# A change to a kernel

A Trainium2 kernel in Tile for eight cores. Each change is traced through the code before it is run; then its result is given, and at the end why.

## The inputs

From the reference program:

~~~python
D_MODEL = 1024
BATCH = 1
SEQ = 256
DEPTH = 2
DEC_BATCH = 1
DEC_SEQ = 512
PAST_LEN = 128
N_MIXERS = 2
N_LAYERS_A = (DEPTH + 1) // 2
N_LAYERS_B = DEPTH // 2
MIX_WIDTH = 3 * D_MODEL // 4
GROUP_DIM = 64
N_GROUPS = MIX_WIDTH // GROUP_DIM
CHUNK = 128
N_MEM = 256
XATTN_WIDTH = D_MODEL // 4
XATTN_HEADS = 4
XATTN_HEAD_DIM = XATTN_WIDTH // XATTN_HEADS
HYENA_ORDER = 2
FILTER_EMB = 33
FILTER_BANDS = (FILTER_EMB - 1) // 2
FILTER_HIDDEN = 64
D_FF = 2816
NORM_EPS = 1e-6
LN_EPS = 1e-5
DECAY_TARGET = 1e-2
FAST_DECAY_PCT = 0.3
SLOW_DECAY_PCT = 1.5
kernel_name = "hybrid_gmlp_hyena_encoder"
~~~

The reference program's inputs, by name, type and shape, before any split over the cores:

~~~text
x_prompt: bfloat16 [1, 256, 1024]
x_sample: bfloat16 [1, 512, 1024]
mem_prompt: bfloat16 [1, 256, 1024]
mem_sample: bfloat16 [1, 256, 1024]
norm_mix_pre: bfloat16 [2, 1024]
norm_mix_post: bfloat16 [2, 1024]
norm_ffn_pre: bfloat16 [2, 1024]
norm_ffn_post: bfloat16 [2, 1024]
norm_mem: bfloat16 [2, 1024]
a_w_in: bfloat16 [1, 1024, 1792]
a_ln_g: bfloat16 [1, 768]
a_ln_b: bfloat16 [1, 768]
a_w_s: bfloat16 [1, 12, 128, 128]
a_b_s: bfloat16 [1, 12, 128]
b_w_in: bfloat16 [1, 1024, 2560]
b_sconv_w: bfloat16 [1, 3, 2304]
b_sconv_b: bfloat16 [1, 2304]
b_filt_w1: bfloat16 [1, 33, 64]
b_filt_b1: bfloat16 [1, 64]
b_filt_w2: bfloat16 [1, 64, 64]
b_filt_b2: bfloat16 [1, 64]
b_filt_w3: bfloat16 [1, 64, 3072]
b_filt_freq: bfloat16 [1, 64]
b_filt_bias: bfloat16 [1, 2, 768]
xattn_w_kv: bfloat16 [2, 1024, 512]
w_out: bfloat16 [2, 1024, 1024]
ffn_w_up: bfloat16 [2, 1024, 5632]
ffn_conv_w: bfloat16 [2, 3, 2816]
ffn_conv_b: bfloat16 [2, 2816]
ffn_w_down: bfloat16 [2, 2816, 1024]
~~~

## The kernel

This version passes the check below. Parts that the changes do not touch are left out, as marked.

~~~python
import math
import numpy as np
import ml_dtypes
import concourse.bass as bass
from concourse import mybir
BF = mybir.dt.bfloat16
F32 = mybir.dt.float32
I32 = mybir.dt.int32
ACT = mybir.ActivationFunctionType
ALU = mybir.AluOpType
AX = mybir.AxisListType
G8 = [list(range(8))]
C8 = ("core_a", "core_b", "hbm")
def input_shard_spec():
    return {
        "x_prompt": (None, C8, None),
        "x_sample": (None, C8, None),
        "mem_prompt": (None, C8, None),
        "mem_sample": (None, C8, None),
        "ffn_w_down": (None, C8, None),
        "ffn_conv_w": (None, None, C8),
        "ffn_conv_b": (None, C8),
        "b_filt_bias": (None, None, C8),
    }
class Seq:
    def __init__(self, name, length, out):
        self.n = name
        self.L = length
        self.m = length // 8
        self.nt = length // 128
        self.out = out
        self.units = [Unit(self, i) for i in range(self.m // 32)]
class Unit:
    def __init__(self, seq, i):
        self.q = seq
        self.i = i
        self.n = f"{seq.n}{i}"
        self.off = 32 * i
def host_tables():
    t = np.arange(512)
    ang = np.pi * np.outer(t, t) / 512.0
    C = np.cos(ang)
    S = np.sin(ang)
    alt = (-1.0) ** t
    def tiles(a):
        return a.reshape(-1, 128, a.shape[1]).transpose(1, 0, 2).reshape(128, -1)
    SA = S[:, 0:128].copy()
# ... lines 48 to 50 left out
    IB = S[0:128, :].copy()
# ... lines 52 to 91 left out
def kernel(tc, ins, outs):
    with tc.sbuf_pool(name="sb", bufs=1) as sb, tc.psum_pool(name="ps", bufs=8) as ps:
        et = mybir.EngineType
        with tc.manual_schedule(engines={et.PE, et.Activation, et.DVE, et.SP, et.Pool}):
            Kern(tc, ins, outs, sb, ps).run()
HOP = 0.2
class Task:
    def __init__(self, gen, prio, t):
        self.gen, self.prio, self.t, self.done, self.req, self.eng = gen, prio, t, False, None, None
class Flag:
    def __init__(self, marks, name):
        self.marks, self.name = marks, name
    @property
    def done(self):
        return self.name in self.marks
    @property
    def t(self):
        return self.marks[self.name]
class Order:
    def __init__(self):
        self.free, self.tasks, self.now, self.cur, self.table = {}, [], 0.0, None, None
    def spawn(self, gen, prio=None, t=None):
        if prio is None:
            prio = self.cur.prio
        k = Task(gen, prio, self.now if t is None else t)
        self.tasks.append(k)
        prev = self.cur
        self.advance(k)
        self.cur = prev
        return k
    def advance(self, k):
        self.cur = k
        try:
            k.req = next(k.gen)
        except StopIteration:
            k.done = True
            self.tasks.remove(k)
    def switch(self, req):
        return 1.3 if len(req) > 3 and req[3] != self.table else 0.0
# ... lines 131 to 157 left out
class Kern:
    def __init__(self, tc, ins, outs, sb, ps):
        self.tc, self.nc, self.ins, self.outs, self.sb, self.ps = tc, tc.nc, ins, outs, sb, ps
        self.ld_after = None
        self.S = Seq("s", 512, 1)
        self.P = Seq("p", 256, 0)
    def T(self, shape, dt, name, bufs=None, tag=None):
        kw = {} if bufs is None else {"bufs": bufs}
        if tag is not None:
            kw["tag"] = tag
        return self.sb.tile(shape, dt, name=name, **kw)
    def bank(self):
        return self.ps.tile([128, 512], F32, name="bank", tag="bank")
    def ld(self, out, in_, **kw):
        d = self.nc.sync.dma_start(out=out, in_=in_, **kw)
        if self.ld_after is not None:
            self.tc.add_manual_dep(d.ins, self.ld_after.ins.name, mybir.DependencyInfo(
                mybir.DependencyClass.Sync, mybir.DependencyReason.DATA), reason="keep the DMA queues free")
            self.ld_after = None
        return d
    def load_consts(self):
        nc, ins = self.nc, self.ins
# ... lines 180 to 187 left out
        S, P = self.S, self.P
# ... lines 189 to 210 left out
    def ldg(self, nm):
        tag = {"norm_mix_pre": "Zs", "norm_mix_post": "t1s", "norm_ffn_pre": "t2s", "norm_ffn_post": "Ys"}.get(nm)
        self.graw[nm] = self.T([4, 2, 256], BF, "graw_" + nm, tag=tag)
        self.ld(self.graw[nm][:], self.ins[nm].rearrange("l (q c) -> q l c", q=4))
    def gain(self, nm, l):
        yield "pe", .15
        pt = self.bank()
        self.nc.tensor.matmul(pt[:, 0:256], self.spread, self.graw[nm][:, l, :], start=True, stop=True)
        yield "A", .35
        t = self.T([128, 256], BF, f"g_{nm}{l}")
        self.nc.scalar.copy(t[:], pt[:, 0:256])
        self.gp[nm, l] = t
    def gains(self):
        for l in range(2):
            for nm in ("norm_mix_post", "norm_ffn_pre", "norm_ffn_post") + (("norm_mix_pre",) if l else ()):
                yield from self.gain(nm, l)
    def load_rows(self):
        ins, R = self.ins, self.rows
# ... lines 229 to 231 left out
        self.ld(R[8:11, :].rearrange("t (s c) -> t s c", s=3)[:, :, 0:96],
                ins["b_sconv_w"][0].rearrange("t (s c) -> t s c", s=3)[:, :, bass.ds(self.pid * 96, 96)])
        self.ld(R[11:12, :].rearrange("t (s c) -> t s c", s=3)[:, :, 0:96],
                ins["b_sconv_b"].rearrange("t (s c) -> t s c", s=3)[:, :, bass.ds(self.pid * 96, 96)])
        self.ld(R[12:14, 0:96], ins["b_filt_bias"][0])
        for c, nm in enumerate(("a_ln_g", "a_ln_b")):
            for (o, n, base) in ((0, 64, 0), (64, 32, 512)):
                self.ld(R[14 + c:15 + c, o:o + n], ins[nm][0:1, bass.ds(self.pid * n + base, n)])
    def columns(self):
        yield "pe", .2
        pt = self.bank()
        for j in range(3):
            self.nc.tensor.matmul(pt[:, 16 * j:16 * j + 16], self.rows[:, 128 * j:128 * j + 128], self.ident[0:16, 0:16], start=True, stop=True)
        yield "D", .1
        cols = self.T([128, 3, 16], F32, "cols")
        self.nc.vector.tensor_copy(cols[:], pt[:, 0:48].rearrange("p (j c) -> p j c", j=3))
        self.cw = [cols[:, :, 0:4], cols[:, :, 4:8]]
        self.sw = cols[0:96, :, 8:12]
        self.fb = cols[0:96, 0, 12:14]
        self.lng = cols[0:96, 0, 14:15]
    def load_mem(self):
        self.memin = {}
        for q, nm in ((self.S, "mem_sample"), (self.P, "mem_prompt")):
            t = self.T([128, 256], BF, "memin" + q.n)
            self.ld(t[:], self.ins[nm][0].rearrange("t (q c) -> (t q) c", q=4))
            self.memin[q.n] = t
        self.ldg("norm_mem")
    def dyn(self, ap, base, step, n):
        return ap[:, bass.ds(self.pid * step + base, n)]
    def load_mix0_a(self):
        ins = self.ins
        w = ins["a_w_in"][0]
        self.w0 = self.T([128, 8, 2, 96], BF, "w0", tag="win")
        for uv in (1, 0):
            for (o, n, base) in ((0, 64, 0), (64, 32, 512)):
                src = self.dyn(w, uv * 768 + base, n, n).rearrange("(k p) c -> p k c", p=128)
                self.ld(self.w0[:, :, uv, o:o + n], src)
    def load_wq(self, i):
        w = self.ins["a_w_in" if i == 0 else "b_w_in"][0]
        off = 1536 if i == 0 else 2304
        t = self.T([128, 8, 256], BF, f"wq{i}", tag="wq")
        for h in range(2):
            self.ld(t[:, 4 * h:4 * h + 4], w[512 * h:512 * h + 512, off:off + 256].rearrange("(k p) c -> p k c", p=128))
        return t
    def load_wkv(self, i):
        t = self.T([128, 8, 512], BF, f"wkv{i}", tag="wkv")
        w = self.ins["xattn_w_kv"][i]
        for h in range(4):
            self.ld(t[:, 2 * h:2 * h + 2], w[256 * h:256 * h + 256, :].rearrange("(k p) c -> p k c", p=128))
        return t
    def load_mix0_b(self):
        ins = self.ins
        lnr = self.T([1, 96], BF, "lnr")
        for (o, n, base) in ((0, 64, 0), (64, 32, 512)):
            self.ld(lnr[:, o:o + n], ins["a_ln_b"][0:1, bass.ds(self.pid * n + base, n)])
        self.lnr = lnr
        ws = self.T([128, 2, 128], BF, "ws")
        bs = self.T([1, 2, 128], BF, "bs")
        for e, idx in ((0, self.pid), (1, self.pid // 2 + 8)):
            self.ld(ws[:, e, :], ins["a_w_s"][0, bass.ds(idx, 1)].rearrange("a t s -> (a t) s"))
            self.ld(bs[:, e, :], ins["a_b_s"][0, bass.ds(idx, 1)])
        self.bs, self.ws = bs, ws
    def prep0(self):
        nc = self.nc
        yield "D", .1
        self.ones = self.T([1, 64], BF, "ones")
        nc.vector.memset(self.ones[:], 1.0)
        onec = self.T([128, 1], BF, "onec")
        nc.vector.memset(onec[:], 1.0)
        yield "pe", .2
        pt = self.bank()
        for e in range(2):
            nc.tensor.matmul(pt[:, e * 128:e * 128 + 128], self.ws[:, e, :], self.ident, start=True, stop=True)
        yield "D", .4
        self.wsT = self.T([128, 2, 128], BF, "wsT")
        nc.vector.tensor_copy(self.wsT[:], pt[:, 0:256].rearrange("p (e s) -> p e s", e=2))
        yield "pe", .2
        pr = self.bank()
        nc.tensor.matmul(pr[0:1, 0:256], onec[:], self.wsT[:].rearrange("p e s -> p (e s)"), start=True, stop=True)
        yield "D", .3
        rs = self.T([1, 2, 128], F32, "rsum")
        nc.vector.tensor_copy(rs[:], pr[0:1, 0:256].rearrange("p (e s) -> p e s", e=2))
        f1 = self.T([1, 2, 128], F32, "bsf")
        nc.vector.tensor_copy(f1[:], self.bs[:])
        f2 = self.T([1, 96], F32, "lnbf")
        nc.vector.tensor_copy(f2[:], self.lnr[:])
        f3 = self.T([1, 64], F32, "onesf")
        nc.vector.memset(f3[:], 1.0)
        yield "pe", .6
        pb = self.bank()
        for e, (o, n) in enumerate(((0, 64), (64, 32))):
            nc.tensor.matmul(pb[o:o + n, 0:128], f2[:, o:o + n], rs[:, e, :], start=True, stop=False)
            nc.tensor.matmul(pb[o:o + n, 0:128], f3[:, 0:n], f1[:, e, :], start=False, stop=True)
        yield "D", .3
        self.spb = self.T([96, 128], F32, "spb")
        nc.vector.tensor_copy(self.spb[:], pb[0:96, 0:128])
    def load_wout(self, i):
        w = self.ins["w_out"][i]
        wo = self.T([96, 8, 1024], BF, f"wo{i}", tag="wo")
        wa = self.T([128, 2, 1024], BF, f"wa{i}", tag="wa")
        self.ld(wa[:], w[768:1024].rearrange("(t p) d -> p t d", p=128))
        if i == 0:
            for r in range(0, 8, 2):
                self.ld(wo[0:64, r:r + 2, :], w[64 * r:64 * r + 128].rearrange("(r p) d -> p r d", p=64))
            for r in range(0, 8, 4):
                self.ld(wo[64:96, r:r + 4, :], w[512 + 32 * r:512 + 32 * r + 128].rearrange("(r p) d -> p r d", p=32))
        else:
            for r in range(0, 8, 2):
                self.ld(wo[:, r:r + 2, :], w[96 * r:96 * r + 192].rearrange("(r p) d -> p r d", p=96))
        return wo, wa
    MT = ((0, 128), (128, 128), (256, 96))
    def load_ffn(self, i):
        ins = self.ins
        wu = self.T([128, 8, 2, 352], BF, f"wu{i}", tag="wu")
        w = ins["ffn_w_up"][i]
        for k in range(0, 8, 2):
            for e in range(2):
                self.ld(wu[:, k:k + 2, e, :], self.dyn(w[128 * k:128 * k + 256], 2816 * e, 352, 352).rearrange("(k p) c -> p k c", p=128))
        wd = self.T([128, 3, 1024], BF, f"wd{i}", tag="wd")
        for j, (o, n) in enumerate(self.MT):
            self.ld(wd[0:n, j, :], ins["ffn_w_down"][i, o:o + n, :])
        return wu, self.cw[i], wd
    def load_mix1(self):
        ins, nc = self.ins, self.nc
        w = ins["b_w_in"][0]
        self.w1 = self.T([128, 8, 3, 96], BF, "w1", tag="win")
        for s in range(3):
            self.ld(self.w1[:, :, s, :], self.dyn(w, 768 * s, 96, 96).rearrange("(k p) c -> p k c", p=128))
    def rsqrt(self, v, n, pref):
        y = self.T([128, n], F32, pref + "y", bufs=2)
        self.nc.gpsimd.tensor_tensor(y[:], v, self.mhalf[:, 0:n], ALU.pow)
        return y
    def rstd0(self, src, pref, out):
        nc = self.nc
        yield "A", .5
        junk = self.T([128, 256], BF, "junk")
        ss = self.T([128, 1], F32, pref + "ss", bufs=2)
        nc.scalar.activation(junk[:], src, ACT.Square, accum_out=ss[:])
        yield "pe", .2
        pt = self.bank()
        nc.tensor.matmul(pt[:, 0:1], self.M2, ss[:], start=True, stop=True)
        yield "D", .1
        v = self.T([128, 1], F32, pref + "v", bufs=2)
        nc.vector.tensor_scalar(v[:], pt[:, 0:1], 1e-6, None, ALU.add)
        yield "G", .6
        out.append(v)
        out.append(self.rsqrt(v[:], 1, pref))
    def normT(self, x, r, g, dst, pref):
        nc = self.nc
        yield "D", .4
        xn = self.T([128, 256], BF, "xn" + pref, bufs=1)
        nc.vector.scalar_tensor_tensor(xn[:], x, r[:, 0:1], g[:], ALU.mult, ALU.mult)
        yield "pe", .15
        pt = self.bank()
        for b in range(2):
            nc.tensor.matmul(pt[:, b * 128:b * 128 + 128], xn[:, b * 128:b * 128 + 128], self.ident, start=True, stop=True)
        yield "D", .4
        nc.vector.tensor_copy(dst.rearrange("p (h b) m -> p b h m", b=2),
                              pt[:, 0:256].rearrange("p (b h m) -> p b h m", b=2, h=4))
    def new_hn(self, q):
        q.hn = self.T([128, 8, q.L], BF, "hn" + q.n)
    def gather_hn(self, u):
        yield "G", .8
        yield "X", 1.5, 1.3
        q = u.q
        dst = q.hn[:].rearrange("p k (r u m) -> p u k r m", r=8, m=32)[:, u.i]
        src = q.own[:, :, u.off:u.off + 32]
        with self.tc.collective(replica_groups=G8, shared_outs=[dst], sems=1, stream=u.n) as cc:
            inc = cc.remote_dma_broadcast_einops(dst, src, remote_sem=cc.sems[0], repeat="R p k m -> S p k R m")
            cc.wait_inc(cc.sems[0], inc, acquire=[dst])
    def new_own(self, q):
        q.own = self.T([128, 8, q.m], BF, "own" + q.n)
    def first(self, u, g):
        yield "pe", .2
        px = self.bank()
        self.nc.tensor.matmul(px[:, 0:256], self.perm, u.xraw[:], start=True, stop=True)
        o = []
        yield from self.rstd0(px[:, 0:256], "n" + u.n, o)
        u.xe, r = o
        yield [self.t_g0]
        yield from self.normT(px[:, 0:256], r, self.gp[g], u.q.own[:, :, u.off:u.off + 32], u.n)
        yield "A", .35
        u.xin = self.T([128, 256], BF, "xin" + u.n)
        self.nc.scalar.copy(u.xin[:], px[:, 0:256])
        u.x = u.xin
        yield from self.gather_hn(u)
    def boundary(self, u, po, gpost, gpre):
        nc = self.nc
        n = u.n
        po = po[:, 0:256]
        yield "D", .4
        t0 = self.T([128, 256], F32, "t0" + n)
        nc.vector.tensor_tensor(t0[:], po, gpost[:], ALU.mult)
        st = self.T([128, 3], F32, "bst" + n)
        junk = self.T([128, 256], BF, "junk")
        nc.scalar.activation(junk[:], po, ACT.Square, accum_out=st[:, 0:1])
        if gpre is not None:
            yield "D", .4
            junk2 = self.T([128, 256], BF, "junk2")
            nc.vector.tensor_tensor_reduce(junk2[:], u.x[:], t0[:], 2.0, 0.0, ALU.mult, ALU.add, st[:, 1:2])
            nc.scalar.activation(junk[:], t0[:], ACT.Square, accum_out=st[:, 2:3])
        yield "pe", .25
        pt = self.bank()
        ncol = 1 if gpre is None else 3
        nc.tensor.matmul(pt[:, 0:ncol], self.M2, st[:, 0:ncol], start=True, stop=True)
        yield "D", .1
        v = self.T([128, 4], F32, "bv" + n)
        nc.vector.tensor_scalar(v[:, 0:1], pt[:, 0:1], 1e-6, None, ALU.add)
        if gpre is not None:
            nc.vector.tensor_copy(v[:, 1:3], pt[:, 1:3])
        yield "G", .6
        r = self.rsqrt(v[:, 0:1], 1, "br" + n)
        if gpre is None:
            yield "D", .4
            u.xb = self.T([128, 256], BF, "xb" + n)
            nc.vector.scalar_tensor_tensor(u.xb[:], t0[:], r[:, 0:1], u.x[:], ALU.mult, ALU.add)
            return
        yield "D", .15
        a = self.T([128, 1], F32, "ba" + n)
        nc.vector.scalar_tensor_tensor(a[:], v[:, 2:3], r[:, 0:1], v[:, 1:2], ALU.mult, ALU.add)
        yield "D", .15
        xe = self.T([128, 1], F32, "bxe" + n, bufs=2)
        nc.vector.scalar_tensor_tensor(xe[:], a[:], r[:, 0:1], u.xe[:], ALU.mult, ALU.add)
        u.xe = xe
        r2 = self.rsqrt(xe[:], 1, "bq" + n)
        yield "D", .4, .5
        nx = u.x if u.x is not u.xin else self.T([128, 256], F32, "x" + n)
        nc.vector.scalar_tensor_tensor(nx[:], t0[:], r[:, 0:1], u.x[:], ALU.mult, ALU.add)
        u.x = nx
        yield from self.normT(nx[:], r2, gpre, u.q.own[:, :, u.off:u.off + 32], n)
    def mem_prep(self, si, q):
        yield "pe", .2
        px = self.bank()
        self.nc.tensor.matmul(px[:, 0:256], self.perm, self.memin[q.n][:], start=True, stop=True)
        o = []
        yield from self.rstd0(px[:, 0:256], "mem" + q.n, o)
        if si == 0:
            self.t_gm = self.od.spawn(self.gains_mem())
        yield [self.t_gm]
        for i in range(2):
            yield from self.normT(px[:, 0:256], o[1], self.gp["norm_mem", i], self.memT[i][:, :, 32 * si:32 * si + 32], "m" + q.n)
    def gains_mem(self):
        for i in range(2):
            yield from self.gain("norm_mem", i)
    def kv(self, i, wkv):
        nc = self.nc
        yield "pe", .8
        pk = self.bank()
        for j in range(2):
            for k in range(8):
                nc.tensor.matmul(pk[:, j * 64:j * 64 + 64], wkv[:, k, 128 * j:128 * j + 128], self.memT[i][:, k, :], start=k == 0, stop=k == 7)
        yield "pe", 1.2
        pv = self.bank()
        for k in range(8):
            nc.tensor.matmul(pv[0:64, 0:256], self.memT[i][:, k, :], wkv[:, k, 256:512], start=k == 0, stop=k == 7)
        yield "A", .3
        ko = self.T([128, 128], BF, f"ko{i}", tag="ko")
        nc.scalar.copy(ko[:], pk[:, 0:128])
        yield "A", .4
        vo = self.T([64, 256], BF, f"vo{i}", tag="vo")
        nc.scalar.copy(vo[:], pv[0:64, 0:256])
        yield "G", .8
        yield "X", .8, 1.3
        KT = self.T([128, 8, 128], BF, f"KT{i}", tag="KT")
        V = self.T([128, 4, 256], BF, f"V{i}", tag="V")
        with self.tc.collective(replica_groups=G8, shared_outs=[KT[:], V[:]], sems=2, stream="kv") as cc:
            inc = cc.remote_dma_broadcast_einops(KT[:], ko[:], remote_sem=cc.sems[0], repeat="R p f -> S p R f")
            inc2 = cc.remote_dma_broadcast_einops(V[:], vo[:], remote_sem=cc.sems[1], repeat="R (a j) f -> S (R j) a f", sizes={"a": 4})
            cc.wait_inc(cc.sems[0], inc, acquire=[KT[:]])
            cc.wait_inc(cc.sems[1], inc2, acquire=[V[:]])
        self.KT, self.V = KT, V
    def attn_q(self, q, wq):
        nc = self.nc
        m = q.m
        yield "pe", 1.0
        pq = self.bank()
        for j in range(2):
            for k in range(8):
                nc.tensor.matmul(pq[:, j * m:(j + 1) * m], wq[:, k, 128 * j:128 * j + 128], q.own[:, k, :], start=k == 0, stop=k == 7)
        yield "A", .3
        q.qT = self.T([128, 2, m], BF, "qT" + q.n)
        nc.scalar.copy(q.qT[:], pq[:, 0:2 * m].rearrange("p (j m) -> p j m", j=2))
    def attn_e(self, q, e, pT):
        nc = self.nc
        m = q.m
        si = 0 if q.n == "s" else 1
        ktv = self.KT[:].rearrange("p r (j s a c) -> p j s a r c", j=2, s=2, a=2)
        yield "pe", .25
        sc = self.bank()
        for j in range(2):
            nc.tensor.matmul(sc[j * m:(j + 1) * m, 0:256], q.qT[64 * e:64 * e + 64, j, :], ktv[64 * e:64 * e + 64, j, si],
                             start=True, stop=True, tile_position=(64 * e, j * m))
        yield "D", .35
        mx = self.T([128, 1], F32, "mx" + q.n, bufs=2)
        nc.vector.reduce_max(mx[0:2 * m], sc[0:2 * m, 0:256], axis=AX.X)
        yield "D", .1, .1
        nm = self.T([128, 1], F32, "nm" + q.n, bufs=2)
        nc.vector.tensor_scalar(nm[0:2 * m], mx[0:2 * m], -0.125, None, ALU.mult)
        yield "A", .5, 0, "exp"
        pe = self.T([128, 256], BF, "pe" + q.n, bufs=2)
        sm = self.T([128, 1], F32, "sm" + q.n, bufs=2)
        nc.scalar.activation(pe[0:2 * m], sc[0:2 * m, 0:256], ACT.Exp, bias=nm[0:2 * m, 0:1], scale=0.125, accum_out=sm[0:2 * m])
        yield "D", .1, .1
        rs = self.T([128, 1], F32, "rs" + q.n, bufs=2)
        nc.vector.reciprocal(rs[0:2 * m], sm[0:2 * m])
        yield "D", .2
        pn = self.T([128, 256], BF, "pn" + q.n, bufs=2)
        nc.vector.tensor_scalar(pn[0:2 * m], pe[0:2 * m], rs[0:2 * m, 0:1], None, ALU.mult)
        yield "pe", .2
        for a in range(2):
            o = (e * 2 + a) * 2 * m
            nc.tensor.matmul(pT[:, o:o + 2 * m], pn[0:2 * m, 128 * a:128 * a + 128], self.ident[0:2 * m, 0:2 * m], start=True, stop=True)
    def attn(self, q, tq):
        nc = self.nc
        m = q.m
        si = 0 if q.n == "s" else 1
        yield [tq, self.t_kv]
        pT = self.bank()
        yield [self.od.spawn(self.attn_e(q, e, pT)) for e in range(2)]
        yield "A", .5
        pTs = self.T([128, 4, 2 * m], BF, "pTs" + q.n)
        nc.scalar.copy(pTs[:], pT[:, 0:8 * m].rearrange("p (x m) -> p x m", x=4))
        yield "pe", .4
        po = self.bank()
        for j in range(2):
            for e in range(2):
                hd = 2 * j + e
                for a in range(2):
                    nc.tensor.matmul(po[64 * e:64 * e + 64, j * m:(j + 1) * m], self.V[:, 2 * si + a, hd * 64:hd * 64 + 64],
                                     pTs[:, 2 * e + a, j * m:(j + 1) * m], start=a == 0, stop=a == 1)
        yield "A", .3
        q.oT = self.T([128, 2, m], BF, "oT" + q.n, bufs=2)
        nc.scalar.copy(q.oT[:], po[:, 0:2 * m].rearrange("p (j m) -> p j m", j=2))
    def mix0_u(self, q):
        nc = self.nc
        yield "pe", 2.0 * q.nt / 4
        pu = self.bank()
        for k in range(8):
            nc.tensor.matmul(pu[0:96, 0:q.L], self.w0[:, k, 0, :], q.hn[:, k, :], start=k == 0, stop=k == 7)
        yield "A", .15 + .1 * q.nt, 0, "gelu"
        q.uT = self.T([96, q.L], BF, "uT" + q.n, tag="h0" + q.n)
        nc.scalar.activation(q.uT[:], pu[0:96, 0:q.L], ACT.Gelu_apprx_tanh)
    def mix0(self, q):
        nc = self.nc
        nt = q.nt
        yield "pe", 0.4 * nt
        pv = self.bank()
        for i in range(nt):
            for k in range(8):
                nc.tensor.matmul(pv[:, i * 96:i * 96 + 96], q.hn[:, k, i * 128:i * 128 + 128], self.w0[:, k, 1, :], start=k == 0, stop=k == 7)
        tu = self.od.spawn(self.mix0_u(q))
        yield "A", .15 + .07 * q.nt, 0, "gelu"
        q.gv = self.T([128, nt, 96], BF, "gv" + q.n)
        nc.scalar.activation(q.gv[:], pv[:, 0:nt * 96].rearrange("p (i c) -> p i c", i=nt), ACT.Gelu_apprx_tanh)
        yield "D", .5
        sq = self.T([128, nt, 96], F32, "sq" + q.n, tag="sq" + q.n)
        nc.vector.tensor_mul(sq[:], q.gv[:], q.gv[:])
        st = self.T([128, 2, nt], F32, "st" + q.n)
        yield "D", .4
        nc.vector.reduce_sum(st[:, 0, :], q.gv[:], axis=AX.X)
        yield "D", .4
        nc.vector.reduce_sum(st[:, 1, :], sq[:], axis=AX.X)
        yield "G", .8
        yield "X", .2, 1.3
        q.stg = self.T([128, 8, 2 * nt], F32, "stg" + q.n)
        with self.tc.collective(replica_groups=G8, shared_outs=[q.stg[:]], sems=1, stream=q.n) as cc:
            inc = cc.remote_dma_broadcast_einops(q.stg[:], st[:].rearrange("p a i -> p (a i)"), remote_sem=cc.sems[0], repeat="R p f -> S p R f")
            cc.wait_inc(cc.sems[0], inc, acquire=[q.stg[:]])
        yield "D", .1, .1
        tot = self.T([128, 2 * nt], F32, "tot" + q.n)
        nc.vector.reduce_sum(tot[:], q.stg[:].rearrange("p r c -> p c r"), axis=AX.X)
        yield "D", .1, .1
        mu = self.T([128, nt], F32, "mu" + q.n)
        nc.vector.tensor_scalar(mu[:], tot[:, 0:nt], 1.0 / 768, None, ALU.mult)
        yield "D", .1, .1
        m2 = self.T([128, nt], F32, "m2" + q.n)
        nc.vector.tensor_mul(m2[:], mu[:], mu[:])
        yield "D", .1, .1
        va = self.T([128, nt], F32, "va" + q.n)
        nc.vector.scalar_tensor_tensor(va[:], tot[:, nt:2 * nt], 1.0 / 768, m2[:], ALU.mult, ALU.subtract)
        yield "D", .1, .1
        nc.vector.tensor_scalar(va[:], va[:], 0.0, 1e-5, ALU.max, ALU.add)
        yield "G", .6
        r = self.rsqrt(va[:], nt, "ln" + q.n)
        vf = self.T([128, nt, 96], BF, "vf" + q.n)
        for i in range(nt):
            yield "D", .12
            nc.vector.tensor_scalar(vf[:, i, :], q.gv[:, i, :], mu[:, i:i + 1], r[:, i:i + 1], ALU.subtract, ALU.mult)
        yield [self.t_prep0]
        yield "pe", .1 * nt
        pm = self.bank()
        for e, (o, n) in enumerate(((0, 64), (64, 32))):
            for i in range(nt):
                c = slice(i * 128, i * 128 + 128)
                nc.tensor.matmul(pm[o:o + n, c], vf[:, i, o:o + n], self.wsT[:, e, :], start=True, stop=True)
        yield "D", .15 * nt
        mm = self.T([96, nt, 128], BF, "mm" + q.n, bufs=2, tag="fg" + q.n)
        nc.vector.scalar_tensor_tensor(mm[:], pm[0:96, 0:q.L].rearrange("p (i t) -> p i t", i=nt), self.lng[:, 0:1],
                                       self.spb[:].unsqueeze(1).to_broadcast([96, nt, 128]), ALU.mult, ALU.add)
        yield [tu]
        yield "D", .1 * nt
# ... lines 633 to 635 left out
    def send_mix(self, q, mix):
        yield "G", .8
        yield "X", .5, 1.3
        q.mr = self.T([96, 8, q.m], BF, "mr" + q.n)
        with self.tc.collective(replica_groups=G8, shared_outs=[q.mr[:]], sems=1, stream=q.n) as cc:
            inc = cc.remote_dma_broadcast_einops(q.mr[:], mix[:].rearrange("p (s m) -> p s m", s=8), remote_sem=cc.sems[0], rearrange="R q S f -> S q R f")
            cc.wait_inc(cc.sems[0], inc, acquire=[q.mr[:]])
# ... lines 643 to 659 left out
    def out_unit(self, u, w, gpost, gpre):
        o = []
        yield from self.wout(u, w, o)
        yield from self.boundary(u, o[0], gpost, gpre)
        yield from self.gather_hn(u)
    def conv3(self, psrc, L, w, tmp):
        nc = self.nc
        yield "A", .15 + .4 * L / 512
        nc.scalar.activation(tmp, psrc, ACT.Identity, bias=w[:, 3:4], scale=w[:, 1:2])
        yield "D", .1 + .55 * L / 512
        nc.vector.scalar_tensor_tensor(tmp[:, 1:L], psrc[:, 0:L - 1], w[:, 0:1], tmp[:, 1:L], ALU.mult, ALU.add)
        yield "D", .1 + .55 * L / 512
        nc.vector.scalar_tensor_tensor(tmp[:, 0:L - 1], psrc[:, 1:L], w[:, 2:3], tmp[:, 0:L - 1], ALU.mult, ALU.add)
    def sconv(self, q, s, pp):
        nc = self.nc
        L = q.L
        tmp = self.T([96, L], F32, "ctmp" + q.n, bufs=3, tag="fc" + q.n)
        yield from self.conv3(pp[0:96, 0:L], L, self.sw[:, s, :], tmp[:])
        yield "A", .5 * L / 512
        o = self.T([96, L], BF, f"h{s}{q.n}", tag=f"h{s}{q.n}")
        nc.scalar.copy(o[:], tmp[:])
        q.st[s] = o
    def mix1(self, q):
        nc = self.nc
        L = q.L
        q.st = {}
        ts = []
        for s in (0, 1, 2):
# ... lines 688 to 691 left out
            if s == 0:
                self.mark("in1" + q.n)
            ts.append(self.od.spawn(self.sconv(q, s, pp)))
            if s == 1:
                conv1 = self.od.spawn(self.lconv0(q, ts[0]))
        yield ts
        yield [conv1]
# ... lines 699 to 704 left out
    def lconv0(self, q, t0):
        yield [t0, self.t_filt]
        yield from self.lconv_f(q, q.st[0])
        q.pre = q.st[0]
    def lconv_f(self, q, z):
# ... lines 710 to 719 left out
        W = nt * 96
        Z = self.T([128, 2, W], BF, "Z" + q.n, bufs=1)
        t1 = self.T([128, 2, W], BF, "t1" + q.n, bufs=1)
        t2 = self.T([128, 2, W], BF, "t2" + q.n, bufs=1)
        q.Y = self.T([128, 2, W], BF, "Y" + q.n, bufs=1)
        yield [self.od.spawn(self.lconv_h(q, cs, zt, Z, t1, t2, o)) for cs in range(2)]
        yield "D", .25 * nt / 4
        nc.vector.tensor_tensor(q.Y[:, 0], t1[:, 0], t2[:, 1], ALU.subtract)
# ... lines 728 to 747 left out
        py = self.bank()
# ... lines 749 to 758 left out
    def fwd(self, q, cs, i, j):
        st = 512 // q.L
        if cs == 1 and j == 0:
            return (self.tSA if st == 1 else self.tSAp)[:, i, :]
        t = self.tC if cs == 0 else self.tS
        return t[:, i, j * 128 * st:(j * 128 + 127) * st + 1:st]
    def inv(self, q, cs, j):
        st = 512 // q.L
        if cs == 1 and j == 0:
            return self.tIB if st == 1 else self.tIBp
        t = self.tC if cs == 0 else self.tS
        return t[:, j, 0:511 * 1 + 1:st] if st == 1 else t[:, j, 0:511:2]
    def load_tables(self):
        t = self.T([128, 512 * 8 + 512 + 256 + 512 + 256], BF, "dft")
        W = t.shape[1]
# ... lines 774 to 783 left out
    def load_filt(self):
        ins, ld = self.ins, self.nc.scalar.dma_start
        self.fvr = self.T([3, 64], BF, "fvr")
        for c, nm in enumerate(("b_filt_freq", "b_filt_b1", "b_filt_b2")):
            ld(out=self.fvr[c:c + 1, :], in_=ins[nm][0:1, :])
        self.feat = self.T([33, 768], F32, "feat", tag="recvs1")
        ld(out=self.feat[:], in_=self.d_feat[:, :])
        self.w1b = self.T([33, 64], BF, "fw1b")
        ld(out=self.w1b[:], in_=ins["b_filt_w1"][0])
        self.w2b = self.T([128, 64], BF, "fw2b")
        for e in range(2):
            ld(out=self.w2b[64 * e:64 * e + 64], in_=ins["b_filt_w2"][0])
    def load_filt3(self):
        self.w3 = self.T([128, 4, 96], BF, "fw3")
        w3 = self.ins["b_filt_w3"][0].rearrange("h (x c) -> h x c", x=4)
        for e in range(2):
            self.ld(self.w3[64 * e:64 * e + 64], w3[:, :, bass.ds(self.pid * 96, 96)])
    def sin_layer(self, pts, bcol, out):
# ... lines 802 to 807 left out
        MAGIC = 12582912.0
# ... lines 809 to 820 left out
        nc.scalar.activation(out, arg[:], ACT.Sin)
    def filt_mlp(self):
        nc = self.nc
        yield "pe", .2
        pv = self.bank()
        for e in range(2):
            nc.tensor.matmul(pv[64 * e:64 * e + 64, 0:3], self.fvr[:], self.ident[0:3, 0:3], start=True, stop=True)
        yield "D", .3
        self.fv = self.T([128, 3], F32, "fv")
        nc.vector.tensor_copy(self.fv[:], pv[:, 0:3])
        self.fw1 = self.T([33, 64], F32, "fw1")
        nc.vector.tensor_copy(self.fw1[:], self.w1b[:])
        self.fw2 = self.T([128, 64], F32, "fw2")
        nc.vector.tensor_copy(self.fw2[:], self.w2b[:])
        yield "pe", 1.4
        h1 = self.T([128, 384], F32, "fh1")
        pts = []
        for e in range(2):
            pt = self.bank()
            nc.tensor.matmul(pt[64 * e:64 * e + 64, 0:384], self.fw1[:], self.feat[:, 384 * e:384 * e + 384], start=True, stop=True, tile_position=(0, 64 * e))
            pts.append(pt)
        yield from self.sin_layer(pts, 1, h1[:])
        yield "pe", 1.4
        self.h2 = self.T([128, 384], BF, "fh2")
        pts = []
        for e in range(2):
            pt = self.bank()
            s = slice(64 * e, 64 * e + 64)
            nc.tensor.matmul(pt[s, 0:384], self.fw2[s], h1[s], start=True, stop=True, tile_position=(64 * e, 64 * e))
            pts.append(pt)
        yield from self.sin_layer(pts, 2, self.h2[:])
# ... lines 852 to 868 left out
            yield "D", .3
            nc.vector.tensor_tensor(hpm[:, t, 0, :], hv[:, 0:192], hv[:, 192:384], ALU.add)
            yield "D", .3
            nc.vector.tensor_tensor(hpm[:, t, 1, :], hv[:, 0:192], hv[:, 192:384], ALU.subtract)
        for q, t0, wc in ((self.S, 0, 0), (self.P, 4, 1)):
            nt, L = q.nt, q.L
            q.AD = self.T([128, 2, 2, nt, 96], BF, "AD" + q.n)
            q.B = self.T([128, 2, nt, 96], BF, "B" + q.n)
            st = 512 // L
            for j in range(nt):
                for cs in range(2):
                    tab = self.tC if cs == 0 else self.tS
                    yield "pe", .1 * nt
                    pt = self.bank()
                    for i in range(nt):
                        nc.tensor.matmul(pt[:, 0:192], tab[:, i, j * 128 * st:(j * 128 + 127) * st + 1:st], hpm[:, t0 + i, cs, :], start=i == 0, stop=i == nt - 1)
                    yield "A", .35
                    dst = q.AD[:, :, 0, j, :] if cs == 0 else q.B[:, :, j, :]
                    sc = self.f32c[:, 128 + wc:129 + wc] if j == 0 else 1.0 / L
                    nc.scalar.activation(dst, pt[:, 0:192].rearrange("p (o c) -> p o c", o=2), ACT.Identity, scale=sc)
            yield "pe", .1 * nt
            pt = self.bank()
            for i in range(nt):
                nc.tensor.matmul(pt[0:1, 0:192], self.tSA[:, i, 0:1], hpm[:, t0 + i, 0, :], start=i == 0, stop=i == nt - 1)
            yield "D", .4
            nc.vector.tensor_copy(q.AD[:, :, 1].rearrange("p o j c -> p o (j c)"), q.AD[:, :, 0].rearrange("p o j c -> p o (j c)"))
            yield "A", .3
            nc.scalar.activation(q.AD[0:1, :, 1, 0, :], pt[0:1, 0:192].rearrange("p (o c) -> p o c", o=2), ACT.Identity, scale=0.5 / L)
    def up(self, q, wu, j, e, bank, split):
        o, n = self.MT[j]
        nu = len(q.units)
        for u in range(nu if split else 1):
            yield "pe", 2.1 * q.L / 512 / (nu if split else 1)
            if not split or nu == 1:
                dst, src = bank[0:n, 0:q.L], q.hn[:]
            else:
                dst = bank[0:n, :].rearrange("p (r u m) -> p u r m", r=8, u=nu)[:, u]
                src = q.hn[:].rearrange("p k (r u m) -> p k u r m", r=8, u=nu)[:, :, u]
            for k in range(8):
                self.last_up = self.nc.tensor.matmul(dst, wu[:, k, e, o:o + n], src[:, k], start=k == 0, stop=k == 7)
    def gate(self, q, j, pg, cw, ga):
        o, n = self.MT[j]
        c = self.T([128, q.L], F32, "fc" + q.n, bufs=3)
        yield from self.conv3(pg[0:n, 0:q.L], q.L, cw[0:n, j, :], c[0:n])
        yield "A", .1 + .45 * q.L / 512, 0, "gelu"
        ga.append(self.T([128, q.L], BF, "fg" + q.n, bufs=2))
        self.nc.scalar.activation(ga[0][0:n], c[0:n], ACT.Gelu_apprx_tanh)
    def glu(self, q, j, tg, ga, pv, acts):
        yield [tg]
        o, n = self.MT[j]
        nt = q.nt
        yield "D", .1 + .55 * q.L / 512
        a = self.T([128, nt, 8, 16], BF, f"fa{j}" + q.n, bufs=1)
        self.nc.vector.tensor_tensor(a[0:n].rearrange("p i s c -> p s i c"),
                                     ga[0][0:n].rearrange("p (s i c) -> p s i c", s=8, i=nt),
                                     pv[0:n, 0:q.L].rearrange("p (s i c) -> p s i c", s=8, i=nt), ALU.mult)
        acts[j] = a
    def ffn(self, q, wts, post, layer):
        wu, cw, wd = wts
        tg, ga, tv, acts = {}, {0: [], 1: [], 2: []}, [], {}
        for (e, j) in ((0, 0), (0, 1), (1, 0), (0, 2), (1, 1), (1, 2)):
            b = self.bank()
            yield from self.up(q, wu, j, e, b, e == 0 and j == 0)
            if e == 0 and j == 1:
                self.mark(f"up{layer}{q.n}")
            if e == 0:
                tg[j] = self.od.spawn(self.gate(q, j, b, cw, ga[j]))
            else:
                tv.append(self.od.spawn(self.glu(q, j, tg[j], ga[j], b, acts)))
        yield tv
        if layer == 0:
            self.new_hn(q)
        ts = []
        for u in q.units:
            part = self.T([128, 2, 1024], BF, "part" + u.n)
            cs = []
            for i2 in range(2):
                for h in range(2):
                    yield "pe", .75
                    pd = self.bank()
                    for j, (o, n) in enumerate(self.MT):
                        self.nc.tensor.matmul(pd[:], acts[j][0:n, 2 * u.i + i2].rearrange("p s c -> p (s c)"), wd[0:n, j, h * 512:h * 512 + 512], start=j == 0, stop=j == 2)
                    cs.append(self.od.spawn(self.down_copy(part, i2, h, pd)))
            ts.append(self.od.spawn(self.down_send(u, part, cs, post)))
        self.mark(f"ffn{layer}{q.n}")
        yield ts
    def down_copy(self, part, i2, h, pd):
        yield ("A", .55) if h == 0 else ("D", .65)
        if h == 0:
            self.nc.scalar.copy(part[:, i2, 0:512], pd[:])
        else:
            self.nc.vector.tensor_copy(part[:, i2, 512:1024], pd[:])
    def down_send(self, u, part, cs, post):
        yield cs
        yield "G", .8
        yield "X", 1.5, 1.3
        u.recv = self.T([128, 2, 1024], BF, "recv" + u.n)
        with self.tc.collective(replica_groups=G8, shared_outs=[u.recv[:]], sems=1, stream=u.n) as cc:
            inc = cc.remote_dma_broadcast_einops(u.recv[:], part[:], remote_sem=cc.sems[0], rearrange="R (S p) i f -> S (R p) i f")
            cc.wait_inc(cc.sems[0], inc, acquire=[u.recv[:]])
        yield "pe", .4
        po = self.bank()
        for i in range(2):
            for h in range(4):
                self.nc.tensor.matmul(po[32 * h:32 * h + 32, 0:256], self.sel[:, i, :], u.recv[:, i, h * 256:(h + 1) * 256], start=i == 0, stop=i == 1,
                                      tile_position=(0, 32 * h))
        yield from post(u, po)
    def final(self, u):
        q = u.q
        yield "G", .8
        yield "X", 1.5, 1.3
        fin = self.T([128, 8, 256], BF, "fin" + u.n, tag="part" + u.n)
        with self.tc.collective(replica_groups=G8, shared_outs=[fin[:]], sems=1, stream=u.n) as cc:
            inc = cc.remote_dma_broadcast_einops(fin[:], u.xb[:], remote_sem=cc.sems[0], repeat="R p f -> S p R f")
            cc.wait_inc(cc.sems[0], inc, acquire=[fin[:]])
        for h in range(4):
            self.ld(self.outs[q.out][0].rearrange("(r m) d -> m r d", r=8)[u.off:u.off + 32, :, h * 256:(h + 1) * 256], fin[h * 32:(h + 1) * 32])
    def post0(self, u, po):
        yield from self.boundary(u, po, self.gp["norm_ffn_post", 0], self.gp["norm_mix_pre", 1])
        yield from self.gather_hn(u)
    def post1(self, u, po):
        yield from self.boundary(u, po, self.gp["norm_ffn_post", 1], None)
        yield from self.final(u)
    def trunk(self, q):
        sp = self.od.spawn
        gp = self.gp
        pr = self.od.cur.prio
        self.new_own(q)
        self.new_hn(q)
        yield [sp(self.first(u, ("norm_mix_pre", 0))) for u in q.units]
        tq = sp(self.attn_q(q, self.wq), pr + 1)
        ta = sp(self.attn(q, tq), pr + 1)
        yield from self.mix0(q)
        self.mark("mix0" + q.n)
        yield [ta, self.t_gains, self.t_loads0]
        self.mark("att0" + q.n)
        self.new_own(q)
        self.new_hn(q)
        yield [sp(self.out_unit(u, self.wo0, gp["norm_mix_post", 0], gp["norm_ffn_pre", 0])) for u in q.units]
        self.mark("out0" + q.n)
        self.new_own(q)
        yield from self.ffn(q, self.ff0, self.post0, 0)
        yield [self.t_loads1]
        tq = sp(self.attn_q(q, self.wq), pr + 1)
        ta = sp(self.attn(q, tq), pr + 1)
        yield from self.mix1(q)
        yield [ta, self.t_loads2, self.t_filt]
        self.new_own(q)
        self.new_hn(q)
        yield [sp(self.out_unit(u, self.wo1, gp["norm_mix_post", 1], gp["norm_ffn_pre", 1])) for u in q.units]
        self.mark("out1" + q.n)
        yield [self.t_loads3]
        yield from self.ffn(q, self.ff1, self.post1, 1)
    def mark(self, n):
        self.marks[n] = self.od.now
    def until(self, *ns):
        return [Flag(self.marks, n) for n in ns]
    def aux(self):
        sp = self.od.spawn
        self.memT = [self.T([128, 8, 64], BF, f"memT{i}") for i in range(2)]
        yield [sp(self.mem_prep(si, q)) for si, q in enumerate((self.S, self.P))]
        yield from self.kv(0, self.wkv)
    def aux1(self):
        yield [self.t_mlp, self.t_cols]
        yield from self.filters()
    def loads0(self):
        yield [self.t_cols]
        self.ff0 = self.load_ffn(0)
    def loads1(self):
        yield self.until("mix0s", "mix0p", "att0s", "att0p", "up0s")
        self.ld_after = self.last_up
        self.load_mix1()
        self.wkv = self.load_wkv(1)
        self.wq = self.load_wq(1)
        self.t_kv = self.od.spawn(self.kv(1, self.wkv), 2, self.od.now + 8)
    def loads2(self):
        yield [self.t_loads1] + self.until("out0s", "out0p")
        self.wo1 = self.load_wout(1)
    def loads3(self):
        yield self.until("ffn0p", "ffn0s", "in1p", "in1s")
        self.ld_after = self.last_in
        self.ff1 = self.load_ffn(1)
    def run(self):
        S, P = self.S, self.P
        od = self.od = Order()
        self.marks = {}
        self.load_consts()
        self.load_mix0_a()
        self.load_mem()
        self.wkv = self.load_wkv(0)
        self.wq = self.load_wq(0)
        self.load_filt3()
        self.load_rows()
        for nm in ("norm_mix_post", "norm_ffn_pre", "norm_ffn_post"):
            self.ldg(nm)
        self.load_mix0_b()
        self.load_tables()
        self.wo0 = self.load_wout(0)
        self.t_g0 = od.spawn(self.gain("norm_mix_pre", 0), 0, 4.0)
        self.t_cols = od.spawn(self.columns(), 3, 23.0)
        self.t_mlp = od.spawn(self.filt_mlp(), 2, 7.0)
        self.t_prep0 = od.spawn(self.prep0(), 3, 24.0)
        self.t_gains = od.spawn(self.gains(), 3, 26.0)
        self.t_kv = od.spawn(self.aux(), 2, 14.0)
        self.t_filt = od.spawn(self.aux1(), 3, 32.0)
        self.t_loads0 = od.spawn(self.loads0(), 1, 20.0)
        self.t_loads1 = od.spawn(self.loads1(), 1)
        self.t_loads2 = od.spawn(self.loads2(), 1)
        self.t_loads3 = od.spawn(self.loads3(), 1)
        od.spawn(self.trunk(S), 0, 5.0)
        od.spawn(self.trunk(P), 1, 5.0)
        od.run()
~~~

## The check

Each version is built for the chip and then run in the instruction-level simulator with its race detector on. The run must end, and the outputs must be finite and agree with the reference within bounds. A version can fail by a data race, a semaphore race, a deadlock, NaN or inf, wrong values, a read of memory that it has not written, or a refusal by the build. The simulator fills memory that was never written with NaN and refuses most reads of bytes that still belong to an earlier tile. Tile gives a tile its slot at its first write; tiles of one tag take their slots in the order in which the code first writes them, while other ready work may be reordered; a deadlock over slots is found when the kernel is built. The race detector takes semaphore waits and drains, with what follows from them, as order. Queue order serves between TensorE's matmuls and transposes, except in the row-tile case below; on another engine it does not order a compute instruction's write after an earlier compute instruction's read, whatever the distance. It also counts as data races, when nothing orders them, two engines on one PSUM bank and 32-partition quadrant, reads included; two matmuls from different row tiles of one tiling mode into one bank and quadrant; and two Pool instructions in which different Q7 cores both read or both write the same 16 partitions, the cores being counted from each operand's start partition. A wait on an engine's compute instruction covers its earlier compute instructions. Most reads of SBUF or PSUM bytes last written under another tensor's name are refused, padding included.

## Change 1, to the kernel above

~~~diff
--- before.py
+++ after.py
@@ -429,6 +429,7 @@
             yield "D", .4
             junk2 = self.T([128, 256], BF, "junk2")
             nc.vector.tensor_tensor_reduce(junk2[:], u.x[:], t0[:], 2.0, 0.0, ALU.mult, ALU.add, st[:, 1:2])
+            junk = self.T([128, 256], BF, "junk")
             nc.scalar.activation(junk[:], t0[:], ACT.Square, accum_out=st[:, 2:3])
         yield "pe", .25
         pt = self.bank()
@@ -1066,11 +1067,11 @@
         self.wo0 = self.load_wout(0)
         self.t_g0 = od.spawn(self.gain("norm_mix_pre", 0), 0, 4.0)
         self.t_cols = od.spawn(self.columns(), 3, 23.0)
-        self.t_mlp = od.spawn(self.filt_mlp(), 2, 7.0)
+        self.t_mlp = od.spawn(self.filt_mlp(), 1, 7.0)
         self.t_prep0 = od.spawn(self.prep0(), 3, 24.0)
         self.t_gains = od.spawn(self.gains(), 3, 26.0)
         self.t_kv = od.spawn(self.aux(), 2, 14.0)
-        self.t_filt = od.spawn(self.aux1(), 3, 32.0)
+        self.t_filt = od.spawn(self.aux1(), 1, 32.0)
         self.t_loads0 = od.spawn(self.loads0(), 1, 20.0)
         self.t_loads1 = od.spawn(self.loads1(), 1)
         self.t_loads2 = od.spawn(self.loads2(), 1)
~~~

### Trace

1. Diff, in order.
   - Hunk 1, `boundary`: `junk = self.T([128, 256], BF, "junk")` is added before the second Square. It touches the SBUF tag "junk" (bufs=1, 512 bytes per partition).
   - Hunk 2a: `filt_mlp` goes from priority 2 to 1, start 7.0 kept. It touches its place in the issue order, its PSUM banks, and `feat` (tag "recvs1").
   - Hunk 2b: `aux1` (which runs `filters`) goes from 3 to 1, start 32.0 kept. It touches issue order, banks and `q.AD`, `q.B`.

2. Hunk 1, legality and bytes. The new tile has the shape, dtype and name of the one above, so "junk" keeps its one slot and SBUF does not grow. ScalarE writes it as the activation output; `accum_out=st[:, 2:3]` is unchanged. Nothing reads `junk`, so no first read can find it unwritten.

3. Hunk 1, order of the two writes. ScalarE writes junk A from `po`, then junk B from `t0`. B takes A's slot at B's first write, after A's only access. Both sit on ScalarE, and Tile tracks the release and adds the semaphores. `rstd0` already hands this tag from one single-write tile to the next, three units and two memories in turn. The race question is answered by that release dependency.

4. Does the reallocation matter for deadlock? Before the change, one junk was written in two steps with `yield "D", .4` between. Were another unit's junk first written there, it would need the only slot while the first tile still had a later write on the same queue: a cycle. With the change every junk has one write and no access after the next tile's first write. For s0, s1, p0 in any interleaving the chain is write, release, write. The hunk removes a hazard that reordering could expose.

5. Could the earlier `filt_mlp` read something too soon? It reads `ident`, and `fvr`, `w1b`, `w2b`, `feat`, these four all DMA destinations of `load_filt`, whose call is not printed. `load_consts` and `run` of `Order` are partly left out. The spawn stays after all loads in `run`, and Tile puts a DMA wait on the reads, so priority alone cannot outrun them.

6. `feat` holds "recvs1" until the first-layer matmuls. The next holder is `u.recv` of s1 in `down_send`, reached within `ffn` layer 0. Moving the MLP earlier moves the last read of `feat` earlier, the safe direction.

7. Does any consumer depend on priority? `aux1` yields `[self.t_mlp, self.t_cols]`, so `h2` and the columns exist. `lconv0` yields `[t0, self.t_filt]`, and the trunk yields `self.t_filt` again. `mix0` uses `self.lng` with only `self.t_prep0` awaited. `columns` (23.0) and `prep0` (24.0) keep equal priority 3; `columns` has two steps, while `prep0` has seven. `filters` cannot delay `columns`, because it waits for it.

8. Banks: eight slots. Can the new interleaving put a ninth first write before a needed reader? `first` holds three `px`, and `mem_prep` two. `filt_mlp` holds two `pts` per layer, and the printed part of `filters` one `pt` at a time, each read by ScalarE or VectorE at the next step. In attention each trunk can hold two `sc`, or `pT` and one `sc`, four together; a filter bank makes five, and a `mix0` bank can add more. `Order.run` is left out, so this count stays open: possible, not shown.

9. Other waits. `loads1`, `loads2` and `loads3` gate on marks, not priority, so `wkv`, `wq`, `wo`, `wu` and `wd` are reloaded after their readers are queued. Collectives are created in one deterministic order on all eight cores, each with its own `cc.sems`; neither promoted task sends one in printed lines. Increments and waits keep their pairing.

10. PSUM conflicts: the filter-transform matmuls use K=128, and the MLP's second layer puts row tiles 0 and 64 in separate banks. Two live tiles never share a bank, and a bank passes to the next tile under the release dependency of step 3, so reordering makes no new unordered bank pair. Scratch tags in `sin_layer` and `filters` are left out.

11. Weighing. The riskiest new access is the second Square into a fresh "junk"; the release of the single-write tile before it closes it. What remains is a slot deadlock from the reordering, in banks or unseen scratch tags; no printed line leads there. The forecast is a pass, with deadlock the likeliest alternative.

Verdict before the run: it passes the check (chance of passing: 77 in 100).

### Result

The version passed the check.

## Why change 1 passed

A near version deadlocked:

~~~text
concourse.bass_interp.DeadlockException: Deadlock detected!
Tile junk_2336 (needed by I-2337, InstActivation from kernel.py::427) is waiting for a slot of tag 'junk' (without tag= or offset=, a tile's tag is its name) of pool 'sb' (bufs=1); all of that tag's slots are held by junk_2331.
If the tiles on a line above must be live at the same time, raise bufs= for their tag or give some of them another tag.
Core 0, ins I-2339, InstMatmult from kernel.py::436 deadlocked waiting for instruction I-2337, InstActivation from kernel.py::427 to complete in instruction I-2339
[cut]
~~~

From that version to this one:

~~~diff
--- before.py
+++ after.py
@@ -430,4 +430,5 @@
             junk2 = self.T([128, 256], BF, "junk2")
             nc.vector.tensor_tensor_reduce(junk2[:], u.x[:], t0[:], 2.0, 0.0, ALU.mult, ALU.add, st[:, 1:2])
+            junk = self.T([128, 256], BF, "junk")
             nc.scalar.activation(junk[:], t0[:], ACT.Square, accum_out=st[:, 2:3])
         yield "pe", .25
~~~

The easiest place to break was the single "junk" slot (bufs=1) once the promoted tasks change how units interleave. In `boundary` the first Square writes `junk` from `po`, then `yield "D", .4` hands control to other tasks. Among them may be `rstd0` or another unit's `boundary`, whose Square, the first write of a `junk` of its own, claims the slot. If the second Square still wrote the first tile, that tile could not be released until an activation issued after the newcomer's first write.

The near version shows it: `junk_2336`, needed by I-2337, waits for a slot of tag 'junk' held by `junk_2331`, and matmul I-2339 waits for I-2337. The two versions differ only in the added `junk = self.T([128, 256], BF, "junk")`, which does no more than move the second Square to a tile of its own, so the holder is a tile whose second Square was still to come on ScalarE; the message does not print that instruction.

With the line, each junk has one write directly after its allocation, with no yield between, so each holder is released before the next first write. The rule about slots comes from the message and the stated check. The unedited kernel kept the two-write tile; what protected it was its task order under the old priorities, likely with no other junk written in that gap.

On a chip. No chip run of this version is shown, and a pass in the simulator leaves that open.

The trace in hindsight. The forecast was right. Step 4 decided it: it found the two-write tile across `yield "D", .4` and the cycle that the near version then hit.

Step 7's statements hold: `columns` yields twice, `prep0` seven times, and `filters` waits for `columns`. They do not by themselves prove that `self.lng` is set before `mix0` uses it, since no printed line makes `prep0` wait for `columns`; the pass settles it for this build.

Step 8 is false in saying that each `pt` in the printed part of `filters` is read at the next step by ScalarE or VectorE: the last `pt` of each sequence is read two steps on, after a VectorE copy that does not touch it, and all the printed reads of `pt` there are on ScalarE. Step 8 left bank pressure open, and step 10 the scratch tags in `sin_layer` and `filters`; the pass settles both for this build. Steps 5, 8 and 10 rested on left-out lines.

To carry over. When task priorities change in a kernel with manual order, check each bufs=1 tag for a tile written again after a yield: another task may first-write the tag in between and close a slot cycle.
